# A change to a kernel

A Trainium2 kernel in Tile. Each change is traced through the code before it is run; then its result is given, and at the end why.

## The inputs

From the reference program:

~~~python
D_MODEL = 2048
BATCH = 1
SEQ = 256
DEPTH = 2
N_MIXERS = 3
HEAD_DIM = 64
ROPE_DIM = HEAD_DIM // 4
ROPE_THETA = 500000.0
NORM_EPS = 1e-5
A_HEADS = D_MODEL // HEAD_DIM
A_KV_HEADS = A_HEADS // 8
A_GROUP = A_HEADS // A_KV_HEADS
A_WIDTH = A_HEADS * HEAD_DIM
A_KV_WIDTH = A_KV_HEADS * HEAD_DIM
A_IN = 2 * A_WIDTH + 2 * A_KV_WIDTH
A_WINDOW = 128
A_QBLOCK = 128
B_HEADS = D_MODEL // HEAD_DIM
B_KV_GROUPS = 4
B_GROUP = B_HEADS // B_KV_GROUPS
B_WIDTH = B_HEADS * HEAD_DIM
B_KV_WIDTH = B_KV_GROUPS * HEAD_DIM
B_N_BRANCH = 3
B_IN = 2 * B_WIDTH + 6 * B_KV_WIDTH + B_N_BRANCH * B_HEADS
CMP_BLOCK = 32
CMP_STRIDE = 16
CMP_HIDDEN = 4 * HEAD_DIM
SLC_BLOCK = 64
SLC_TOPK = 16
B_WINDOW = 512
B_QBLOCK = 64
WIN_QBLOCK = 128
C_WIDTH = D_MODEL
C_IN = 4 * C_WIDTH
CONV_WIDTH = 3
N_A = (DEPTH + 2) // N_MIXERS
N_B = (DEPTH + 1) // N_MIXERS
N_C = DEPTH // N_MIXERS
kernel_name = "hybrid_swa_nsa_shortconv_trunk"
~~~

The reference program's inputs, by name, type and shape:

~~~text
x: float32 [1, 256, 2048]
positions: int32 [1, 256]
norm_w: float32 [2, 2048]
final_norm_w: float32 [2048]
a_w_in: float32 [1, 2048, 4608]
a_sinks: float32 [1, 32]
a_w_out: float32 [1, 2048, 2048]
b_w_in: float32 [1, 2048, 5728]
b_cmp_k_pos: float32 [1, 32, 64]
b_cmp_k_w1: float32 [1, 2048, 256]
b_cmp_k_w2: float32 [1, 256, 64]
b_cmp_v_pos: float32 [1, 32, 64]
b_cmp_v_w1: float32 [1, 2048, 256]
b_cmp_v_w2: float32 [1, 256, 64]
b_w_out: float32 [1, 2048, 2048]
c_w_in: float32 [0, 2048, 8192]
c_conv_w: float32 [0, 3, 2048]
c_w_out: float32 [0, 2048, 2048]
~~~

## The kernel

This version passes the check below.

~~~python
import heapq
import math
from collections import deque
from contextlib import ExitStack
import numpy as np
import concourse.bass as bass
import concourse.tile as tile
from concourse import mybir
from concourse._compat import with_exitstack
F32 = mybir.dt.float32
F32R = mybir.dt.float32r
I32 = mybir.dt.int32
AF = mybir.ActivationFunctionType
OP = mybir.AluOpType
AX = mybir.AxisListType
P = 128
D = 2048
KT = D // P
NT = 2
S = NT * P
NG = 4
HPG = 8
HD = 64
NB = 512
EPS = 1e-5
NEG = -3.0e38
FIRST, LAST = 1 << 20, -(1 << 20)
FLOOR = -1.0e38
NC_CMP = 15
CH = 256
KEYS_B = 2 * S + 16
INV_FREQ = [1.0, 0.1939227432012558, 0.03760603070259094, 0.007292664609849453,
            0.0014142135623842478, 0.00027424818836152554, 5.3182957344688475e-05,
            1.0313385246263351e-05]
MAGIC = 12582912.0
TWO_PI = (6.28125, 0.0019350051879882812, 3.019916050561733e-07)
def _sliced_shape(shape, idx):
    idx = idx if isinstance(idx, tuple) else (idx,)
    out, box, d = [], [], 0
    for i in idx:
        if i is None:
            out.append(1)
            continue
        n = shape[d]
        d += 1
        if isinstance(i, slice):
            r = range(*i.indices(n))
            out.append(len(r))
            box.append((r[0], r[-1] + 1))
        else:
            box.append((i, i + 1))
    return tuple(out) + tuple(shape[d:]), tuple(box)
def _rearranged_shape(shape, pattern, kw):
    def parse(side):
        groups, cur = [], None
        for tok in side.replace("(", " ( ").replace(")", " ) ").split():
            if tok == "(":
                cur = []
            elif tok == ")":
                groups.append(cur)
                cur = None
            elif cur is None:
                groups.append([tok])
            else:
                cur.append(tok)
        return groups
    lhs, rhs = (parse(s) for s in pattern.split("->"))
    size = dict(kw)
    for group, n in zip(lhs, shape):
        free = [a for a in group if a not in size]
        known = math.prod(size[a] for a in group if a in size)
        for a in free:
            size[a] = n // known
    return tuple(math.prod(size[a] for a in g) for g in rhs)
class View:
    def __init__(self, base, steps, shape, dtype, box):
        self.base, self.steps, self.shape, self.dtype, self.box = base, steps, tuple(shape), dtype, box
    def _with(self, step, shape=None, dtype=None, box=None):
        return View(self.base, self.steps + (step,), shape or self.shape, dtype or self.dtype, box or self.box)
    def __getitem__(self, idx):
        shape, box = _sliced_shape(self.shape, idx)
        return self._with(lambda a: a[idx], shape, box=None if self.steps else box)
    def rearrange(self, pattern, **kw):
        return self._with(lambda a: a.rearrange(pattern, **kw), _rearranged_shape(self.shape, pattern, kw))
    def bitcast(self, dt):
        return self._with(lambda a: a.bitcast(dt), dtype=dt)
    def to_broadcast(self, shape):
        return self._with(lambda a: a.to_broadcast(shape), shape)
    def strides(self, ap):
        return self._with(lambda a: bass.AP(tensor=a.tensor, offset=a.offset, ap=[a.ap[0]] + ap),
                          (self.shape[0],) + tuple(n for _, n in ap))
    def resolve(self):
        a = self.base.real()
        for step in self.steps:
            a = step(a)
        return a
class Tile(View):
    def __init__(self, plan, pool, shape, dtype, tag, name, bufs, psum):
        super().__init__(self, (), shape, dtype, None)
        self.pool, self.tag, self.name, self.bufs, self.psum = pool, tag, name, bufs, psum
        self.accesses, self.tile, self.left, self.made = [], None, 0, False
        ring = plan.rings.setdefault((id(pool), tag), [])
        self.before = ring[-1] if ring else None
        self.old = ring[-bufs] if len(ring) >= bufs else None
        ring.append(self)
    def real(self):
        if not self.made:
            if self.before is not None:
                self.before.real()
            self.made = True
            self.tile = self.pool.tile(list(self.shape), self.dtype, tag=self.tag, name=self.name, bufs=self.bufs)
        return self.tile
class Ring:
    def __init__(self, plan, pool, psum=False):
        self.plan, self.pool, self.psum = plan, pool, psum
    def tile(self, shape, dtype, name, tag=None, bufs=1):
        return Tile(self.plan, self.pool, shape, dtype, tag or name, name, bufs, self.psum)
class Engine:
    def __init__(self, plan, name, real):
        self.plan, self.name, self.real = plan, name, real
    def __getattr__(self, method):
        return lambda *args, **kw: self.plan.record(self, method, args, kw)
class Op:
    pass
def _overlap(a, b):
    return a is None or b is None or all(x[0] < y[1] and y[0] < x[1] for x, y in zip(a, b))
def _price(eng, method, args, kw, out, ins):
    n = math.prod(out.shape[1:]) if out is not None else 0
    if eng == "PE":
        lhs = args[1] if len(args) > 1 else kw["lhsT"]
        r = lhs.dtype == F32R
        if method == "transpose":
            return (out.shape[-1] * (1 if r else 2) / 2.4 + 2, 0)
        if r:
            return (max(n, 256) / 2.4 + 2, 0)
        return (n * (4 if out.shape[0] > 64 else 2) / 2.4 + 2, 0)
    if method == "dma_start":
        return (1050 if eng == "POOL" else 60, 2200)
    ptrs = sum(isinstance(kw.get(k), View) for k in ("scale", "bias", "scalar", "scalar1"))
    ptrs += sum(isinstance(a, View) and math.prod(a.shape[1:]) == 1 and n > 2 for a in args[1:])
    psum = any(v.base.psum for v in ins)
    if eng == "ACT":
        return (0.833 * n + (51 if psum else 93) + 93 * ptrs + (93 if "accum_out" in kw else 0), 0)
    if eng == "DVE":
        fast = method in ("tensor_copy", "tensor_scalar") and not psum
        m = max(n, *(math.prod(v.shape[1:]) for v in ins)) if ins else n / 2
        return ((0.52 if fast else 1.042) * m + 69 + 61 * ptrs + 10, 0)
    return (1.667 * n + 185 + (300 if kw.get("op") == OP.pow else 0), 0)
class Plan:
    LATENCY = {"PE": 220, "ACT": 150, "DVE": 150, "POOL": 150, "SP": 0}
    SLACK = {"PE": 400, "ACT": 0, "DVE": 0, "POOL": 0, "SP": 0}
    BYTES_NS = 350.0
    def __init__(self):
        self.rings, self.ops, self.early = {}, [], 0
    def record(self, eng, method, args, kw):
        operands = list(enumerate(args)) + list(kw.items())
        outs = [a for n, a in operands if isinstance(a, View) and n in (0, "out", "accum_out")]
        ins = [a for n, a in operands if isinstance(a, View) and n not in (0, "out", "accum_out")]
        op = Op()
        op.i, op.eng, op.early = len(self.ops), eng.name, self.early
        op.deps, op.order = set(), set()
        def emit():
            def real(a):
                return a.resolve() if isinstance(a, View) else a
            return getattr(eng.real, method)(*[real(a) for a in args], **{k: real(a) for k, a in kw.items()})
        op.emit = emit
        for vs, writes in ((ins, False), (outs, True)):
            for v in vs:
                b = v.base
                if not b.accesses:
                    if b.old is not None:
                        op.deps.update(a[0] for a in b.old.accesses)
                    if b.before is not None and b.before.accesses:
                        op.order.add(b.before.accesses[0][0])
                else:
                    op.order.add(b.accesses[0][0])
                for j, box, wrote, who in b.accesses:
                    if ((writes or wrote) and _overlap(v.box, box)) or (b.psum and who != eng.name):
                        op.deps.add(j)
        for vs, writes in ((ins, False), (outs, True)):
            for v in vs:
                v.base.accesses.append((op.i, v.box, writes, eng.name))
        op.bases = {id(v.base): v.base for v in ins + outs}.values()
        for b in op.bases:
            b.left += 1
        op.deps.discard(op.i)
        op.order.discard(op.i)
        big = [v for v in outs if v is not kw.get("accum_out")]
        op.cost, op.tail = _price(eng.name, method, args, kw, big[0] if big else None, ins)
        op.bytes = 0
        if method == "dma_start":
            v = (outs + ins)[0]
            op.bytes = 4 * math.prod(v.shape)
        self.ops.append(op)
        return op
    def order(self):
        ops = self.ops
        users = [[] for _ in ops]
        left = [0] * len(ops)
        ready = [0.0] * len(ops)
        for op in ops:
            left[op.i] = len(op.deps) + len(op.order)
            for d in op.deps:
                users[d].append((op.i, True))
            for d in op.order:
                users[d].append((op.i, False))
        free = dict.fromkeys(self.LATENCY, 0.0)
        waiting = {e: [] for e in free}
        able = {e: [] for e in free}
        events, dma_free = [0.0], 0.0
        for op in ops:
            if not left[op.i]:
                heapq.heappush(waiting[op.eng], (0.0, op.i))
        started = []
        while events:
            t = heapq.heappop(events)
            moved = True
            while moved:
                moved = False
                for e in free:
                    if free[e] > t:
                        continue
                    while waiting[e] and waiting[e][0][0] <= t:
                        i = heapq.heappop(waiting[e])[1]
                        heapq.heappush(able[e], (i - ops[i].early, i))
                    if not able[e]:
                        if waiting[e]:
                            heapq.heappush(events, waiting[e][0][0])
                        continue
                    i = heapq.heappop(able[e])[1]
                    op = ops[i]
                    op.start = t
                    end = t + op.cost
                    free[e] = end
                    if op.bytes:
                        dma_free = max(dma_free, end + 700) + op.bytes / self.BYTES_NS
                        end = dma_free + 1500
                    heapq.heappush(events, free[e])
                    started.append((t, i))
                    moved = True
                    for u, data in users[i]:
                        o = ops[u]
                        at = t
                        if data:
                            at = end + (0 if o.eng == op.eng and not op.bytes
                                        else self.LATENCY[op.eng] + self.SLACK[o.eng])
                        ready[u] = max(ready[u], at)
                        left[u] -= 1
                        if not left[u]:
                            heapq.heappush(waiting[o.eng], (ready[u], u))
                            heapq.heappush(events, max(t, ready[u]))
        assert len(started) == len(ops)
        self.length = max(op.start + op.cost for op in ops)
        return [ops[i] for _, i in started]
    def emit(self):
        for op in self.order():
            op.emit()
            for b in op.bases:
                b.left -= 1
                if not b.left:
                    b.tile = None
@with_exitstack
def trunk(ctx: ExitStack, tc: tile.TileContext, x, positions, norm_w, final_norm_w,
          a_w_in, a_sinks, a_w_out, b_w_in, kc_pos, kc_w1, kc_w2, vc_pos, vc_w1, vc_w2,
          b_w_out, consts, out):
    nc = tc.nc
    plan = Plan()
    PE, ACT, DVE, POOL, SP = (Engine(plan, n, e) for n, e in (
        ("PE", nc.tensor), ("ACT", nc.scalar), ("DVE", nc.vector), ("POOL", nc.gpsimd), ("SP", nc.sync)))
    sb = Ring(plan, ctx.enter_context(tc.tile_pool(name="sb", bufs=1)))
    pp = Ring(plan, ctx.enter_context(tc.tile_pool(name="pp", bufs=1, space=bass.MemoryType.PSUM)), psum=True)
    ctx.enter_context(tc.manual_schedule())
    def acc_bank(name):
        return pp.tile([P, NB], F32, tag="acc", name=name, bufs=3)
    def s_bank(name):
        return pp.tile([P, NB], F32, tag="s", name=name, bufs=2)
    def t_bank(name, dt=F32):
        return pp.tile([P, 4, P], dt, tag="t", name=name, bufs=2)
    def dram(ap, off, pattern):
        return bass.AP(tensor=ap.tensor, offset=ap.offset + off, ap=pattern)
    def copy(out, in_, scale=1.0):
        ACT.activation(out, in_, AF.Copy, scale=scale)
    pos_i = sb.tile([P, NT], I32, name="pos_i")
    POOL.dma_start(pos_i, dram(positions, 0, [[1, P], [P, NT]]))
    cst = sb.tile([P, P + 8], F32, name="cst")
    SP.dma_start(cst, dram(consts, 0, [[CW, P], [1, P + 8]]))
    ident = cst[:, 0:P]
    xt = [sb.tile([P, D], F32, name=f"x{t}") for t in range(NT)]
    for h in range(2):
        for t in range(NT):
            SP.dma_start(xt[t][:, h * 1024:(h + 1) * 1024],
                         dram(x, t * P * D + h * 1024, [[D, P], [1, 1024]]))
        if h == 0:
            nw = sb.tile([32, 512], F32, tag="q32", name="nw", bufs=2)[:, 0:P]
            SP.dma_start(nw, dram(norm_w, 0, [[P, 32], [1, P]]))
    sinks = sb.tile([P, 32], F32, name="sinks")
    POOL.dma_start(sinks, dram(a_sinks, 0, [[0, P], [1, 32]]))
    identr = sb.tile([P, P], F32R, name="identr")
    DVE.tensor_copy(identr, ident)
    nhalf = sb.tile([P, 1], F32, name="nhalf")
    DVE.memset(nhalf, -0.5)
    posf = sb.tile([P, NT], F32, name="posf")
    DVE.tensor_copy(posf, pos_i)
    ang = sb.tile([P, NT, 8], F32, name="ang")
    for t in range(NT):
        DVE.tensor_scalar(ang[:, t], cst[:, P:P + 8], posf[:, t:t + 1], None, op0=OP.mult)
    red = sb.tile([P, 2, NT, 8], F32, name="red")
    rnd = sb.tile([P, 2, NT, 8], F32, name="rnd")
    for i, shift in enumerate((0.0, 0.25)):
        DVE.tensor_scalar(rnd[:, i], ang, 1.0 / (2.0 * math.pi), shift, op0=OP.mult, op1=OP.add)
        DVE.tensor_scalar(rnd[:, i], rnd[:, i], MAGIC, None, op0=OP.add)
        DVE.tensor_scalar(rnd[:, i], rnd[:, i], -MAGIC, None, op0=OP.add)
        src = ang
        for c in TWO_PI:
            DVE.scalar_tensor_tensor(red[:, i], rnd[:, i], -c, src, op0=OP.mult, op1=OP.add)
            src = red[:, i]
        if i:
            DVE.tensor_scalar(red[:, i], red[:, i], math.pi / 2, None, op0=OP.add)
    lim = float(np.nextafter(np.float32(math.pi), np.float32(0)))
    DVE.tensor_scalar(red, red, lim, -lim, op0=OP.min, op1=OP.max)
    cs = sb.tile([P, NT, 2, 8], F32, name="cs")
    sn = sb.tile([P, NT, 2, 8], F32, name="sn")
    ACT.activation(sn[:, :, 1, :], red[:, 0], AF.Sin)
    ACT.activation(cs[:, :, 0, :], red[:, 1], AF.Sin)
    DVE.tensor_copy(cs[:, :, 1, :], cs[:, :, 0, :])
    DVE.tensor_scalar(sn[:, :, 0, :], sn[:, :, 1, :], -1.0, None, op0=OP.mult)
    mask = sb.tile([P, 4, P], F32, name="mask")
    mask_c = sb.tile([P, NT, 16], F32, name="mask_c")
    for m in (mask, mask_c):
        POOL.memset(m, 0.0)
    for m in (mask[:, 0], mask[:, 2]):
        POOL.affine_select(out=m, in_=m, pattern=[[-1, P]], compare_op=OP.is_ge, fill=NEG,
                           base=0, channel_multiplier=1)
    POOL.affine_select(out=mask[:, 3], in_=mask[:, 3], pattern=[[1, P]], compare_op=OP.is_ge,
                       fill=NEG, base=-1, channel_multiplier=-1)
    for t in range(NT):
        POOL.affine_select(out=mask_c[:, t], in_=mask_c[:, t], pattern=[[-16, 16]],
                           compare_op=OP.is_ge, fill=NEG, base=P * t - 31, channel_multiplier=1)
    mflat = mask.rearrange("p a b -> p (a b)")
    nsink = sb.tile([P, 32], F32, name="nsink")
    DVE.tensor_scalar(nsink, sinks, -1.0, None, op0=OP.mult)
    gT = sb.tile([P, 32], F32, name="gT")
    tb = t_bank("nwT")
    PE.transpose(tb[:, 0, 0:32], nw, ident[0:32, 0:32])
    copy(gT, tb[:, 0, 0:32])
    urgent, queue = deque(), deque()
    state = {"credit": 0.0, "rate": 0.0}
    flags = set()
    def run_one():
        if urgent:
            try:
                return next(urgent[0])
            except StopIteration:
                urgent.popleft()
                return 0.0
        if queue:
            try:
                return next(queue[0])
            except StopIteration:
                queue.popleft()
                return 0.0
        return None
    def background():
        state["credit"] = min(state["credit"] + state["rate"], 2 * state["rate"] + 200)
        while state["credit"] > 0:
            c = run_one()
            if c is None:
                state["credit"] = min(state["credit"], 0.0)
                return
            state["credit"] -= c
    def need(flag):
        while flag not in flags:
            c = run_one()
            assert c is not None, flag
    def new_hT():
        return (sb.tile([P, KT, S], F32R, tag="hT_hi", name="hT_hi"),
                sb.tile([P, KT, S], F32R, tag="hT_lo", name="hT_lo"))
    ssq = [sb.tile([P, NT, 4], F32, name=f"ssq{i}") for i in range(3)]
    rms = [sb.tile([P, NT], F32, name=f"r{i}") for i in range(3)]
    rq = [sb.tile([P, NT], F32, name=f"rq{i}") for i in range(2)]
    rh = [sb.tile([P, NT], F32, name=f"rh{i}") for i in range(2)]
    rbc = sb.tile([P, S], F32, name="rbc")
    def square(i, t, j):
        junk = sb.tile([P, NB], F32, tag="q32", name="junk", bufs=2)
        ACT.activation(junk, xt[t][:, j * NB:(j + 1) * NB], AF.Square, accum_out=ssq[i][:, t, j:j + 1])
    def rstd(i):
        ms = sb.tile([P, NT], F32, tag="ms", name="ms", bufs=2)
        DVE.tensor_reduce(ms, ssq[i], AX.X, OP.add)
        DVE.tensor_scalar(ms, ms, 1.0 / D, EPS, op0=OP.mult, op1=OP.add)
        POOL.tensor_tensor(out=rms[i], in0=ms, in1=nhalf.to_broadcast([P, NT]), op=OP.pow)
    def scales(i):
        rstd(i)
        DVE.tensor_scalar(rq[i], rms[i], HD ** -0.5, None, op0=OP.mult)
        DVE.tensor_scalar(rh[i], rms[i], 0.5, None, op0=OP.mult)
    def scale_rows(i):
        tb = t_bank("rbc")
        for t in range(NT):
            PE.transpose(tb[:, t, :], rh[i][:, t:t + 1].to_broadcast([P, P]), ident)
        copy(rbc, tb[:, 0:2, :].rearrange("p a b -> p (a b)"))
    def hT_col(i, hT, t, j):
        tb = t_bank("xT")
        for k in range(4):
            kt = 4 * j + k
            PE.transpose(tb[:, k, :], xt[t][:, kt * P:(kt + 1) * P], ident)
        for k in range(4):
            kt = 4 * j + k
            g = gT[:, i * KT + kt:i * KT + kt + 1]
            hi = hT[0][:, kt, t * P:(t + 1) * P]
            copy(hi, tb[:, k, :], scale=g)
            DVE.scalar_tensor_tensor(hT[1][:, kt, t * P:(t + 1) * P], tb[:, k, :], g, hi.bitcast(F32),
                                     op0=OP.mult, op1=OP.subtract)
    steps = []
    class Step:
        pass
    def load(st):
        raw = sb.tile([P, 1024], F32, tag="raw", name="raw", bufs=4)
        st.raw = raw
        st.dma(raw)
    def split(st):
        n = st.cols
        plan.early = FIRST
        st.hi = sb.tile([P, 1024], F32R, tag="w_hi", name="w_hi", bufs=3)
        st.lo = sb.tile([P, 1024], F32R, tag="w_lo", name="w_lo", bufs=3)
        copy(st.hi[:, 0:n], st.raw[:, 0:n])
        DVE.tensor_sub(st.lo[:, 0:n], st.raw[:, 0:n], st.hi[:, 0:n])
        plan.early = 0
    def w_dma(w, row0, nk, col0, ncol, width):
        def dma(raw):
            SP.dma_start(raw[:, 0:nk * ncol].rearrange("p (k n) -> p k n", k=nk),
                         dram(w, row0 * width + col0, [[width, P], [P * width, nk], [1, ncol]]))
        return dma
    def add_steps(w, width, col0, kind, act, post, before=None):
        blk = {}
        def mk(i):
            st = Step()
            st.cols = 1024
            st.dma = w_dma(w, i * 2 * P, 2, col0, NB, width)
            def half(b):
                if before:
                    before(i)
                hT = act()
                if i == 0:
                    blk[b] = acc_bank(f"acc{b}")
                ps = blk[b]
                for kk in range(2):
                    kt = 2 * i + kk
                    wh, wl = (w_[:, kk * NB:(kk + 1) * NB] for w_ in (st.hi, st.lo))
                    for pi, (ai, w_) in enumerate(((0, wh), (0, wl), (1, wh))):
                        first = kt == 0 and pi == 0
                        last = kt == KT - 1 and pi == 2
                        if kind == "tok":
                            plan.early = LAST
                            PE.matmul(ps, hT[ai][:, kt, b * P:(b + 1) * P], w_, start=first, stop=last)
                            plan.early = 0
                        else:
                            plan.early = LAST
                            for f in range(2):
                                fc = (2 * b + f) * P
                                PE.matmul(ps[:, f * S:(f + 1) * S], w_[:, fc:fc + P], hT[ai][:, kt, :],
                                          start=first and f == 0, stop=last, skip_group_check=True)
                            plan.early = 0
                if i == KT // 2 - 1:
                    post(b, ps)
            st.halves = [lambda: half(0), lambda: half(1)]
            return st
        for i in range(KT // 2):
            steps.append(mk(i))
    def rope(v, t, nh):
        tmp = sb.tile([P, 2, HPG, 16], F32, tag="rope", name="rope")
        a, b = tmp[:, 0, 0:nh, :], tmp[:, 1, 0:nh, :]
        def bc(tab, lo, n):
            return tab[:, t].rearrange("p a b -> p (a b)")[:, None, lo:lo + n].to_broadcast([P, nh, n])
        POOL.tensor_tensor(out=a, in0=v[:, :, 0:16], in1=bc(cs, 0, 16), op=OP.mult)
        POOL.tensor_tensor(out=b[:, :, 0:8], in0=v[:, :, 8:16], in1=bc(sn, 0, 8), op=OP.mult)
        POOL.tensor_tensor(out=b[:, :, 8:16], in0=v[:, :, 0:8], in1=bc(sn, 8, 8), op=OP.mult)
        POOL.tensor_tensor(out=v[:, :, 0:16], in0=a, in1=b, op=OP.add)
    qs = {}
    def post_q(layer, g):
        def post(t, ps):
            q32 = sb.tile([P, HPG, HD], F32, tag="q32", name="q32", bufs=2)
            copy(q32.rearrange("p h d -> p (h d)"), ps, scale=rq[layer][:, t:t + 1])
            rope(q32, t, HPG)
            s = sb.tile([P, HPG, 2, HD], F32R, tag="qs", name="qs", bufs=2)
            copy(s[:, :, 0, :], q32)
            DVE.tensor_sub(s[:, :, 1, :], q32, s[:, :, 0, :])
            qs[layer, g, t] = s
            flags.add(("q", layer, g, t))
        return post
    def q_transposed(layer, g, t):
        s = qs.pop((layer, g, t))
        qT = sb.tile([P, HPG, P], F32R, tag="qT", name="qT", bufs=2)
        for h in range(2):
            tb = t_bank("qT", F32R)
            for i in range(4):
                PE.transpose(tb[:, i, :], s[:, 4 * h + i].rearrange("p a d -> p (a d)"), identr)
            copy(qT[:, 4 * h:4 * h + 4, :], tb.bitcast(F32))
            yield 230.0
        return qT
    def key_stack(k32, n, name):
        s = sb.tile([P, 2, NG, 2, HD], F32R, tag="qs", name=name, bufs=2)
        src = k32[0:n, :, None, :].to_broadcast([n, NG, 2, HD])
        copy(s[0:n, 0], src)
        DVE.tensor_sub(s[0:n, 1], src, s[0:n, 0])
        return s
    def keys_to(kT, s, off):
        for hl in range(2):
            tb = t_bank("kT", F32R)
            for g in range(NG):
                PE.transpose(tb[:, g, :], s[:, hl, g].rearrange("p a d -> p (a d)"), identr)
            copy(kT[:, :, hl, off:off + P], tb.bitcast(F32))
            yield 230.0
    def post_kv(layer, kT, offs, vt):
        def post(t, ps):
            k32 = sb.tile([P, HPG, HD], F32, tag="q32", name="k32", bufs=2)[:, 0:NG]
            copy(k32.rearrange("p h d -> p (h d)"), ps[:, 0:256], scale=rms[layer][:, t:t + 1])
            DVE.tensor_scalar(vt()[:, t, :], ps[:, 256:512], rms[layer][:, t:t + 1], None, op0=OP.mult)
            rope(k32, t, NG)
            s = key_stack(k32, P, "kstack")
            urgent.append(keys_to(kT(), s, offs[t]))
        return post
    us = {}
    def post_z(layer, g):
        def post(b, ps):
            if b == 0:
                us[layer, g] = sb.tile([P, 4, S], F32, tag="u", name="u", bufs=2)
            u = us[layer, g][:, 2 * b:2 * b + 2, :]
            DVE.tensor_tensor(u, ps.rearrange("p (a b) -> p a b", a=2),
                              rbc[:, None, :].to_broadcast([P, 2, S]), op=OP.mult)
            th = sb.tile([P, 2, S], F32, tag="q32", name="th", bufs=2)
            ACT.activation(th, u, AF.Tanh)
            DVE.scalar_tensor_tensor(u, th, 1.0, u, op0=OP.add, op1=OP.mult)
            if b == 1:
                flags.add(("z", layer, g))
        return post
    def new_aT():
        return (sb.tile([P, KT, S], F32R, tag="aT_hi", name="aT_hi"),
                sb.tile([P, KT, S], F32R, tag="aT_lo", name="aT_lo"))
    def finalize(layer, g, t, pv, aT):
        while ("z", layer, g) not in flags:
            yield None
        u = us[layer, g][:, :, t * P:(t + 1) * P]
        DVE.tensor_tensor(u, u, pv, op=OP.mult)
        hi = aT[0][:, 4 * g:4 * g + 4, t * P:(t + 1) * P]
        copy(hi, u)
        DVE.tensor_sub(aT[1][:, 4 * g:4 * g + 4, t * P:(t + 1) * P], u, hi)
        flags.add(("a", layer, g, t))
        yield 0.0
    def evac(i, out, in_):
        if i % 2:
            DVE.tensor_copy(out, in_)
        else:
            copy(out, in_)
    def pt_tile():
        return sb.tile([P, 4, P], F32, tag="pt", name="pt", bufs=4)
    def pv_pair(pv, v, pts, first, last):
        for par in range(2):
            PE.matmul(pv[par * HD:(par + 1) * HD], v, pts[par], start=first, stop=last)
    def a_scores(g, t, kT, qT, par, sm, nm, den):
        n = (t + 1) * P
        mk = mflat[:, 2 * P:2 * P + n]
        k0 = P - t * P
        per = NB // n
        for i0 in range(0, 4, per):
            ps = s_bank("s")
            for i in range(i0, i0 + per):
                o = ps[:, (i - i0) * n:(i - i0 + 1) * n]
                for hl in range(2):
                    PE.matmul(o, qT[:, 2 * i + par, :], kT[:, g, hl, k0:k0 + n], start=hl == 0, stop=hl == 1)
            for i in range(i0, i0 + per):
                h = g * HPG + 2 * i + par
                DVE.tensor_tensor_reduce(out=sm[0][:, i, 0:n], in0=ps[:, (i - i0) * n:(i - i0 + 1) * n], in1=mk,
                                         scale=-1.0, scalar=nsink[:, h:h + 1], op0=OP.add, op1=OP.min,
                                         accum_out=nm[:, i:i + 1])
                ACT.activation(sm[0][:, i, 0:n], sm[0][:, i, 0:n], AF.Exp, scale=-1.0,
                               bias=nm[:, i:i + 1], accum_out=den[:, i:i + 1])
            yield 220.0 * per
        es = sb.tile([P, 4], F32, tag="es", name="es", bufs=2)
        h0 = g * HPG + par
        DVE.tensor_tensor(es, nm, sinks[:, h0:h0 + 7:2], op=OP.add)
        ACT.activation(es, es, AF.Exp)
        DVE.tensor_tensor(den, den, es, op=OP.add)
        DVE.reciprocal(den, den)
        POOL.tensor_tensor(out=sm[0][:, :, 0:n], in0=sm[0][:, :, 0:n],
                           in1=den[:, :, None].to_broadcast([P, 4, n]), op=OP.mult)
        yield 0.0
    def p_transposed(sms, br, off, k):
        pts = []
        for par in range(2):
            tb = t_bank("pT")
            for i in range(4):
                PE.transpose(tb[:, i, :], sms[par][br][:, i, off:off + P], ident)
            pt = pt_tile()
            evac(par + k, pt, tb)
            pts.append(pt)
            yield 440.0
        return pts
    def sm_tile():
        return sb.tile([P, 4, S], F32, tag="sm", name="sm", bufs=4)
    def pv_blocks(sms, blocks, pv, close):
        prev = None
        for k, (br, off, v) in enumerate(blocks):
            pts = yield from p_transposed(sms, br, off, k)
            if prev:
                pv_pair(pv, *prev, prev_first, False)
                yield 900.0
            prev, prev_first = (v, pts), k == 0
        pv_pair(pv, *prev, prev_first, close)
        yield 900.0
    def zip_pieces(a, b):
        live = [x_ for x_ in (a, b) if x_ is not None]
        while live:
            for x_ in list(live):
                try:
                    yield next(x_)
                except StopIteration:
                    live.remove(x_)
    def pv_bank():
        return pp.tile([P, 4, P], F32, tag="pv", name="pv", bufs=1)
    def a_front(g, t, kT, box):
        while ("q", 0, g, t) not in flags:
            yield None
        qT = yield from q_transposed(0, g, t)
        sms = []
        for par in range(2):
            sm = [sm_tile()]
            nm = sb.tile([P, 4], F32, tag="nm", name="nm", bufs=4)
            den = sb.tile([P, 4], F32, tag="den", name="den", bufs=4)
            yield from a_scores(g, t, kT, qT, par, sm, nm, den)
            sms.append(sm)
        box.append(sms)
    def a_back(g, t, vt, sms, aT):
        pv = pv_bank()
        gs = slice(g * HD, (g + 1) * HD)
        yield from pv_blocks(sms, [(0, i * P, vt[:, t - i, gs]) for i in range(t + 1)], pv, True)
        yield from finalize(0, g, t, pv, aT)
    def pipeline(units, front, back):
        prev = None
        for u in units + [None]:
            box = []
            fr = front(*u, box) if u else None
            bk = back(*prev[0], prev[1]) if prev else None
            yield from zip_pieces(fr, bk)
            prev = (u, box[0]) if u else None
    A_IN = a_w_in.shape[2]
    hT0 = new_hT()
    kTA = sb.tile([P, NG, 2, KEYS_B], F32R, tag="kT", name="kTA")
    vA = sb.tile([P, NT, NG * HD], F32, tag="va", name="vA")
    aTA = new_aT()
    def first_block(i):
        if i not in first_done:
            first_done.add(i)
            j = i // 2 + 1
            if j < 4:
                hT_col(0, hT0, i % 2, j)
            for t, jj in {0: [(0, 0), (0, 1)], 1: [(1, 0), (1, 1)], 2: [(0, 2), (0, 3)], 3: [(1, 2), (1, 3)]}.get(i, []):
                square(0, t, jj)
            if i == 4:
                scales(0)
            if i == 5:
                scale_rows(0)
    first_done = set()
    add_steps(a_w_in[0], A_IN, 2048, "tok", lambda: hT0,
              post_kv(0, lambda: kTA, (P, 0), lambda: vA), before=first_block)
    for g in range(NG):
        add_steps(a_w_in[0], A_IN, g * NB, "tok", lambda: hT0, post_q(0, g))
        add_steps(a_w_in[0], A_IN, 2560 + g * NB, "feat", lambda: hT0, post_z(0, g))
    nA = len(steps)
    hT1 = []
    def out_before(layer):
        def before(i):
            for t in range(NT):
                need(("a", layer, i // 2, t))
        return before
    def hT_gen(j):
        for t in range(NT):
            hT_col(1, hT1[0], t, j)
            yield 440.0
        flags.add(("hT", j))
        if j == 3:
            scales(1)
            yield 0.0
            scale_rows(1)
            yield 220.0
    def post_out_a(j):
        def post(t, ps):
            cols = slice(j * NB, (j + 1) * NB)
            DVE.tensor_tensor(xt[t][:, cols], ps, xt[t][:, cols], op=OP.add)
            square(1, t, j)
            if t == NT - 1:
                if not hT1:
                    hT1.append(new_hT())
                urgent.append(hT_gen(j))
        return post
    for j in range(4):
        add_steps(a_w_out[0], D, j * NB, "tok", lambda: aTA, post_out_a(j),
                  before=out_before(0) if j == 0 else None)
    nA_out = len(steps)
    B_IN = b_w_in.shape[2]
    hT_b = lambda: hT1[0]
    lay = {}
    def b_tiles():
        lay["kT"] = sb.tile([P, NG, 2, KEYS_B], F32R, tag="kT", name="kTB")
        lay["vs"] = sb.tile([P, NT, NG * HD], F32, tag="va", name="vs")
        lay["vw"] = sb.tile([P, NT, NG * HD], F32, tag="vw", name="vw")
        lay["kc"] = [room(NG * P).rearrange("p (g u) -> p g u", g=NG) for _ in range(2)]
        lay["vbd"] = sb.tile([P, NG, P], F32R, tag="vbd", name="vbd")
        lay["gate"] = sb.tile([P, NT, 3, 32], F32, tag="gate", name="gate")
        DVE.memset(lay["kT"][:, :, :, 271:272].bitcast(F32), 0.0)
        DVE.memset(lay["vbd"].bitcast(F32), 0.0)
    def kc_gen(t, s):
        for kind in range(2):
            tb = t_bank("kcT")
            for g in range(NG):
                PE.transpose(tb[:, g, :], s[:, kind * NG + g].rearrange("p a d -> p (a d)"), ident)
            for par in range(2):
                rows = slice(par * HD, (par + 1) * HD)
                evac(par, lay["kc"][kind][rows, :, t * HD:(t + 1) * HD], tb[rows, :, par::2])
            yield 440.0
        if t == NT - 1:
            for kind in range(2):
                yield from mlp_inputs(kind)
    def post_kc(t, ps):
        if t == 0:
            b_tiles()
        s = sb.tile([P, 2 * NG, 2, HD], F32, tag="qs", name="kcdup", bufs=2)
        DVE.tensor_scalar(s, ps.rearrange("p (a d) -> p a d", d=HD)[:, :, None, :].to_broadcast([P, 2 * NG, 2, HD]),
                          rms[1][:, t:t + 1], None, op0=OP.mult)
        urgent.append(kc_gen(t, s))
    mlp = {}
    POS = {0: kc_pos, 1: vc_pos}
    W1 = {0: kc_w1, 1: vc_w1}
    W2 = {0: kc_w2, 1: vc_w2}
    def room(n, rows=P):
        o = mlp["used"]
        mlp["used"] += n
        return mlp["room"][0:rows, o:o + n]
    def mlp_loads():
        mlp["X"] = sb.tile([P, KT * S], F32R, tag="aT_hi", name="X")
        mlp["room"] = sb.tile([P, KT * S], F32, tag="aT_lo", name="room")
        mlp["used"] = 0
        for kind in range(2):
            mlp["pos", kind] = room(P, KT)
            POOL.dma_start(mlp["pos", kind], dram(POS[kind], 0, [[P, KT], [1, P]]))
            mlp["w2", kind] = room(2 * HD).rearrange("p (a d) -> p a d", a=2)
            POOL.dma_start(mlp["w2", kind], dram(W2[kind], 0, [[HD, P], [P * HD, 2], [1, HD]]))
        mlp["fold"] = room(60, 122)
        POOL.dma_start(mlp["fold"], dram(consts, P + 8, [[CW, 122], [1, 60]]))
        mlp["sel"] = room(NG * HD, 60).rearrange("p (a d) -> p a d", a=NG)
        POOL.dma_start(mlp["sel"], dram(consts, P + 68, [[CW, 60], [HD, NG], [1, HD]]))
    def mlp_inputs(kind):
        tb = t_bank("posT")
        PE.transpose(tb[:, 0, 0:KT], mlp["pos", kind], ident[0:KT, 0:KT])
        X = mlp["X"][:, kind * 2048:kind * 2048 + KT * 122].rearrange("p (k m) -> p k m", k=KT)
        posT = tb[:, 0, 0:KT]
        copy(X[:, :, 60], posT)
        DVE.tensor_sub(X[:, :, 121], posT, X[:, :, 60])
        kcT = lay["kc"][kind]
        for g in range(NG):
            src = kcT[:, g, :].strides([[1, KT], [8, NC_CMP]])
            hi = X[:, :, g * NC_CMP:(g + 1) * NC_CMP]
            copy(hi, src)
            DVE.tensor_sub(X[:, :, 61 + g * NC_CMP:61 + (g + 1) * NC_CMP], src, hi)
            if g % 2:
                yield 60.0
        mlp["X", kind] = X
        flags.add(("X", kind))
        yield 0.0
    def mlp_tail(kind, ps):
        H = room(CH)
        copy(H[0:122], ps[0:122, 0:CH])
        yield 0.0
        tb = t_bank("hid")
        for ut in range(2):
            PE.matmul(tb[:, ut, 0:60], H[0:122, ut * P:(ut + 1) * P], mlp["fold"], start=True, stop=True)
        xg, x3 = (room(120).rearrange("p (a b) -> p a b", a=2) for _ in range(2))
        copy(xg, tb[:, 0:2, 0:60])
        DVE.tensor_tensor(x3, xg, xg, op=OP.mult)
        DVE.tensor_scalar(x3, x3, 0.044715, 1.0, op0=OP.mult, op1=OP.add)
        DVE.tensor_tensor(x3, x3, xg, op=OP.mult)
        ACT.activation(x3, x3, AF.Tanh, scale=math.sqrt(2.0 / math.pi))
        DVE.tensor_scalar(xg, xg, 0.5, None, op0=OP.mult)
        DVE.scalar_tensor_tensor(xg, x3, 1.0, xg, op0=OP.add, op1=OP.mult)
        yield 220.0
        yield 0.0
        tb = t_bank("cmp")
        for ut in range(2):
            PE.matmul(tb[0:60, 0, 0:HD], xg[:, ut, :], mlp["w2", kind][:, ut, :], start=ut == 0, stop=ut == 1)
        c32 = room(HD, 60)
        copy(c32, tb[0:60, 0, 0:HD])
        yield 220.0
        if kind == 0:
            s = sb.tile([P, 1024], F32R, tag="qs", name="cstack", bufs=2)[0:60, 0:256].rearrange(
                "p (a b d) -> p a b d", a=2, b=2)
            src = c32[:, None, :].to_broadcast([60, 2, HD])
            copy(s[:, 0], src)
            DVE.tensor_sub(s[:, 1], src, s[:, 0])
            yield 0.0
            tb = t_bank("ckT", F32R)
            for hl in range(2):
                PE.transpose(tb[:, hl, 0:60], s[:, hl].rearrange("p a d -> p (a d)"), identr[0:60, 0:60])
            for hl in range(2):
                copy(lay["kT"][:, :, hl, 256:271],
                     tb[:, hl, 0:60].bitcast(F32).rearrange("p (g c) -> p g c", g=NG))
            yield 110.0
            flags.add("kcmp")
        else:
            yield 0.0
            tb = t_bank("vsel")
            for g in range(NG):
                for b in range(2):
                    PE.matmul(tb[b * HD:(b + 1) * HD, g, 0:HD], mlp["sel"][:, g, :], c32, start=True, stop=True)
            vh = sb.tile([P, 1024], F32R, tag="qs", name="vh", bufs=2)[:, 0:256].rearrange("p (g d) -> p g d", g=NG)
            copy(vh, tb[:, :, 0:HD])
            for b in range(2):
                for hl in range(2):
                    rows = slice(b * HD + hl * 32, b * HD + hl * 32 + 32)
                    o = lay["vbd"][rows, :, b * HD:(b + 1) * HD]
                    if hl == 0:
                        copy(o, vh[rows].bitcast(F32))
                    else:
                        DVE.tensor_sub(o, tb[rows, :, 0:HD], vh[rows])
            yield 900.0
            flags.add("vcmp")
    def add_mlp(kind):
        box = {}
        def mk(i):
            st = Step()
            st.cols = 1024
            st.dma = w_dma(W1[kind][0], i * 4 * P, 4, 0, CH, CH)
            def half(b):
                if i == 0 and b == 0:
                    need(("X", kind))
                    box["ps"] = acc_bank("mlp")
                X = mlp["X", kind]
                ps = box["ps"]
                for kk in (2 * b, 2 * b + 1):
                    kt = 4 * i + kk
                    for pi, w_ in enumerate((st.hi, st.lo)):
                        PE.matmul(ps[0:122, 0:CH], X[:, kt, :], w_[:, kk * CH:(kk + 1) * CH],
                                  start=kt == 0 and pi == 0, stop=kt == KT - 1 and pi == 1)
                if i == 3 and b == 1:
                    urgent.append(mlp_tail(kind, ps))
            st.halves = [lambda: half(0), lambda: half(1)]
            return st
        for i in range(4):
            steps.append(mk(i))
    def gate_gen(g32):
        tb = t_bank("gate")
        for t in range(NT):
            PE.transpose(tb[:, t, 0:96], g32[:, t * P:(t + 1) * P], ident[0:96, 0:96])
        for t in range(NT):
            o = lay["gate"][:, t].rearrange("p a b -> p (a b)")
            ACT.activation(o, tb[:, t, 0:96], AF.Tanh, scale=rh[1][:, t:t + 1])
        DVE.tensor_scalar(lay["gate"], lay["gate"], 0.5, 0.5, op0=OP.mult, op1=OP.add)
        flags.add("gate")
        yield 220.0
    def add_gates():
        box = {}
        def mk(i):
            st = Step()
            st.cols = 8 * 96
            st.dma = w_dma(b_w_in[0], i * 8 * P, 8, 3584, 96, B_IN)
            def half(b):
                if i == 0 and b == 0:
                    box["ps"] = acc_bank("gates")
                ps, hT = box["ps"], hT_b()
                for kk in range(4 * b, 4 * b + 4):
                    kt = 8 * i + kk
                    wh, wl = (w_[:, kk * 96:(kk + 1) * 96] for w_ in (st.hi, st.lo))
                    for pi, (ai, w_) in enumerate(((0, wh), (0, wl), (1, wh))):
                        PE.matmul(ps[0:96, 0:S], w_, hT[ai][:, kt, :], start=kt == 0 and pi == 0,
                                  stop=kt == KT - 1 and pi == 2)
                if i == 1 and b == 1:
                    g32 = room(S, 96)
                    copy(g32, ps[0:96, 0:S])
                    urgent.append(gate_gen(g32))
            st.halves = [lambda: half(0), lambda: half(1)]
            return st
        for i in range(2):
            steps.append(mk(i))
    def b_before(i):
        if i % 2 == 0:
            need(("hT", i // 2))
    def b_add(col, kind, post, before=None):
        add_steps(b_w_in[0], B_IN, col, kind, hT_b, post, before=before)
    aTB = []
    b_add(2048, "tok", post_kc, before=b_before)
    b_add(2560, "tok", post_kv(1, lambda: lay["kT"], (128, 0), lambda: lay["vs"]))
    add_mlp(0)
    b_add(3072, "tok", post_kv(1, lambda: lay["kT"], (272, 400), lambda: lay["vw"]))
    add_mlp(1)
    add_gates()
    for g in range(NG):
        b_add(g * NB, "tok", post_q(1, g))
        b_add(3680 + g * NB, "feat", post_z(1, g))
    nB = len(steps)
    def b_scores(g, t, qT, par, sm, nm, den, sc):
        kT = lay["kT"]
        for i in range(4):
            h = 2 * i + par
            if t == 0:
                spans = [(128, 272)]
            else:
                spans = [(0, 272), (272, 256)]
            banks = []
            for off, n in spans:
                ps = s_bank("s")
                banks.append(ps)
                for hl in range(2):
                    PE.matmul(ps[:, 0:n], qT[:, h, :], kT[:, g, hl, off:off + n], start=hl == 0, stop=hl == 1)
            if t == 0:
                parts = [(banks[0][:, 0:P], mflat[:, 0:P]), (banks[0][:, 144:272], mflat[:, 0:P])]
                pc = banks[0][:, P:P + 16]
            else:
                parts = [(banks[0][:, 0:S], mflat[:, 0:S]), (banks[1][:, 0:S], mflat[:, P:P + S])]
                pc = banks[0][:, S:S + 16]
            n = (t + 1) * P
            for br, (src, mk) in enumerate(parts):
                DVE.tensor_tensor_reduce(out=sm[br][:, i, 0:n], in0=src, in1=mk, scale=-1.0, scalar=-NEG,
                                         op0=OP.add, op1=OP.min, accum_out=nm[:, br, i:i + 1])
                if br == 0:
                    DVE.tensor_tensor(sc[:, h, :], pc, mask_c[:, t, :], op=OP.add)
                ACT.activation(sm[br][:, i, 0:n], sm[br][:, i, 0:n], AF.Exp, scale=-1.0,
                               bias=nm[:, br, i:i + 1], accum_out=den[:, br, i:i + 1])
            yield 230.0 * len(spans)
        DVE.reciprocal(den, den)
        h0 = g * HPG + par
        DVE.tensor_tensor(den, den, lay["gate"][:, t, 1:3, h0:h0 + 7:2], op=OP.mult)
        n = (t + 1) * P
        for br in range(2):
            eng = POOL if br else DVE
            eng.tensor_tensor(out=sm[br][:, :, 0:n], in0=sm[br][:, :, 0:n],
                              in1=den[:, br, :, None].to_broadcast([P, 4, n]), op=OP.mult)
        yield 0.0
    def cmp_softmax(g, t, sc):
        mx = sb.tile([P, HPG], F32, tag="mx", name="mx")
        DVE.tensor_reduce(mx, sc, AX.X, OP.max)
        DVE.tensor_scalar(mx, mx, FLOOR, None, op0=OP.max)
        DVE.tensor_tensor(sc, sc, mx[:, :, None].to_broadcast([P, HPG, 16]), op=OP.subtract)
        ACT.activation(sc, sc, AF.Exp)
        DVE.tensor_reduce(mx, sc, AX.X, OP.add)
        DVE.tensor_scalar(mx, mx, 1e-30, None, op0=OP.max)
        DVE.reciprocal(mx, mx)
        DVE.tensor_tensor(mx, mx, lay["gate"][:, t, 0, g * HPG:(g + 1) * HPG], op=OP.mult)
        POOL.tensor_tensor(out=sc, in0=sc, in1=mx[:, :, None].to_broadcast([P, HPG, 16]), op=OP.mult)
        pc = sb.tile([P, HPG, 2, 2, 16], F32R, tag="pc", name="pc")
        src = sc[:, :, None, :].to_broadcast([P, HPG, 2, 16])
        copy(pc[:, :, :, 0, :], src)
        DVE.tensor_sub(pc[:, :, :, 1, :], src, pc[:, :, :, 0, :])
        return pc
    def b_front(g, t, box):
        while ("q", 1, g, t) not in flags or "kcmp" not in flags or "gate" not in flags:
            yield None
        qT = yield from q_transposed(1, g, t)
        sms = []
        sc = sb.tile([P, HPG, 16], F32, tag="sc", name="sc", bufs=2)
        for par in range(2):
            sm = [sm_tile() for _ in range(2)]
            nm = sb.tile([P, 2, 4], F32, tag="nmb", name="nmb", bufs=4)
            den = sb.tile([P, 2, 4], F32, tag="denb", name="denb", bufs=4)
            yield from b_scores(g, t, qT, par, sm, nm, den, sc)
            sms.append(sm)
        pc = cmp_softmax(g, t, sc)
        yield 0.0
        box.append((sms, pc))
    def b_back(g, t, ctx_):
        sms, pc = ctx_
        if not aTB:
            aTB.append(new_aT())
        while "vcmp" not in flags:
            yield None
        gs = slice(g * HD, (g + 1) * HD)
        vs, vw = lay["vs"], lay["vw"]
        if t == 0:
            blocks = [(0, 0, vs[:, 0, gs]), (1, 0, vw[:, 0, gs])]
        else:
            blocks = [(0, 0, vs[:, 1, gs]), (0, P, vs[:, 0, gs]), (1, 0, vw[:, 0, gs]), (1, P, vw[:, 1, gs])]
        pv = pv_bank()
        yield from pv_blocks(sms, blocks, pv, False)
        tb = t_bank("pcT", F32R)
        for i in range(4):
            PE.transpose(tb[:, i, :], pc[:, 2 * i:2 * i + 2].rearrange("p a b c d -> p (a b c d)"), identr)
        pcT = sb.tile([P, 4, P], F32R, tag="pt", name="pcT", bufs=4)
        copy(pcT, tb.bitcast(F32))
        yield 230.0
        yield 0.0
        PE.matmul(pv.rearrange("p a b -> p (a b)"), lay["vbd"][:, g, :], pcT.rearrange("p a b -> p (a b)"),
                  start=False, stop=True)
        yield 220.0
        yield from finalize(1, g, t, pv, aTB[0])
    gf = {}
    def post_out_b(j):
        def post(t, ps):
            cols = slice(j * NB, (j + 1) * NB)
            if not gf:
                gf["t"] = sb.tile([P, KT * S], F32, tag="hT_hi", name="gf")[:, 0:D]
                POOL.dma_start(gf["t"], dram(final_norm_w, 0, [[0, P], [1, D]]))
            DVE.tensor_tensor(xt[t][:, cols], ps, xt[t][:, cols], op=OP.add)
            square(2, t, j)
            POOL.tensor_tensor(out=xt[t][:, cols], in0=xt[t][:, cols], in1=gf["t"][:, cols], op=OP.mult)
        return post
    for j in range(4):
        add_steps(b_w_out[0], D, j * NB, "tok", lambda: aTB[0], post_out_b(j),
                  before=out_before(1) if j == 0 else None)
    units = [(g, t) for g in range(NG) for t in range(NT)]
    queue.append(pipeline(units, lambda g, t, box: a_front(g, t, kTA, box),
                          lambda g, t, sms: a_back(g, t, vA, sms, aTA)))
    n = len(steps)
    AHEAD, LOADS = 2, 4
    for i, st in enumerate(steps):
        st.idx = i
    for i in range(min(LOADS, n)):
        load(steps[i])
    for t in range(NT):
        hT_col(0, hT0, t, 0)
    for i in range(AHEAD):
        split(steps[i])
    rates = [(0, 450.0), (nA, 900.0), (nA + 8, 600.0), (nA_out, 700.0), (nB, 1200.0)]
    for i, st in enumerate(steps):
        for start, r in rates:
            if i == start:
                state["rate"] = r
        if i == nA_out:
            mlp_loads()
        if i == nA + 8:
            queue.append(pipeline(units, b_front, b_back))
        if i + LOADS < n:
            load(steps[i + LOADS])
        if i + AHEAD < n:
            split(steps[i + AHEAD])
        for h in st.halves:
            h()
            background()
    rstd(2)
    for h in range(2):
        for t in range(NT):
            v = xt[t][:, h * 1024:(h + 1) * 1024]
            if t == 0:
                DVE.tensor_scalar(v, v, rms[2][:, t:t + 1], None, op0=OP.mult)
            else:
                copy(v, v, scale=rms[2][:, t:t + 1])
            SP.dma_start(dram(out, t * P * D + h * 1024, [[D, P], [1, 1024]]), v)
    plan.emit()
CW = P + 8 + 60 + NG * HD
def _consts():
    c = np.zeros((P, CW), np.float32)
    c[:, 0:P] = np.eye(P, dtype=np.float32)
    c[:, P:P + 8] = np.asarray(INV_FREQ, np.float32)
    fold = c[:, P + 8:P + 68]
    for m in range(60):
        fold[m, m] = 1.0
        fold[61 + m, m] = 1.0
    fold[60, :] = 1.0
    fold[121, :] = 1.0
    sel = c[:, P + 68:].reshape(P, NG, 4, 16)
    for g in range(NG):
        for j in range(NC_CMP):
            sel[g * NC_CMP + j, g, :, j] = 1.0
    return c
_INS = ["x", "positions", "norm_w", "final_norm_w", "a_w_in", "a_sinks", "a_w_out", "b_w_in",
        "b_cmp_k_pos", "b_cmp_k_w1", "b_cmp_k_w2", "b_cmp_v_pos", "b_cmp_v_w1", "b_cmp_v_w2", "b_w_out"]
def kernel(**inputs):
    import concourse.bacc as _bacc
    from concourse.bass_utils import run_bass_kernel_spmd as _run
    nc = _bacc.Bacc("TRN2", target_bir_lowering=False, num_devices=1)
    arrays, args = {}, []
    data = {name: np.ascontiguousarray(inputs[name]) for name in _INS}
    data["consts"] = _consts()
    for name, a in data.items():
        arrays[f"in_{name}"] = a
        args.append(nc.dram_tensor(f"in_{name}", a.shape, mybir.dt.from_np(a.dtype), kind="ExternalInput").ap())
    args.append(nc.dram_tensor("out_0", (1, S, D), F32, kind="ExternalOutput").ap())
    with tile.TileContext(nc) as tc:
        trunk(tc, *args)
    r = _run(nc, [arrays], core_ids=[0])
    return r.results[0]["out_0"]
~~~

## The check

Each version is built for the chip and then run in the instruction-level simulator with its race detector on. The run must end, and the outputs must be finite and agree with the reference within bounds. A version can fail by a data race, a semaphore race, a deadlock, NaN or inf, wrong values, a read of memory that it has not written, or a refusal by the build. The simulator fills memory that was never written with NaN and refuses most reads of bytes that still belong to an earlier tile. Tile gives a tile its slot at its first write; tiles of one tag take their slots in the order in which the code first writes them, while other ready work may be reordered; a deadlock over slots is found when the kernel is built. The race detector takes semaphore waits and drains, with what follows from them, as order. Queue order serves between TensorE's matmuls and transposes, except in the row-tile case below; on another engine it does not order a compute instruction's write after an earlier compute instruction's read, whatever the distance. It also counts as data races, when nothing orders them, two engines on one PSUM bank and 32-partition quadrant, reads included; two matmuls from different row tiles of one tiling mode into one bank and quadrant; and two Pool instructions in which different Q7 cores both read or both write the same 16 partitions, the cores being counted from each operand's start partition. A wait on an engine's compute instruction covers its earlier compute instructions. Most reads of SBUF or PSUM bytes last written under another tensor's name are refused, padding included.

## Change 1, to the kernel above

~~~diff
--- before.py
+++ after.py
@@ -148,7 +148,7 @@
     return (1.667 * n + 185 + (300 if kw.get("op") == OP.pow else 0), 0)
 class Plan:
     LATENCY = {"PE": 220, "ACT": 150, "DVE": 150, "POOL": 150, "SP": 0}
-    SLACK = {"PE": 400, "ACT": 0, "DVE": 0, "POOL": 0, "SP": 0}
+    SLACK = {"PE": 0, "ACT": 0, "DVE": 0, "POOL": 0, "SP": 0}
     BYTES_NS = 350.0
     def __init__(self):
         self.rings, self.ops, self.early = {}, [], 0
~~~

### Trace

1. The diff has one hunk. `SLACK["PE"]` in `Plan` goes from 400 to 0. It touches no shape, index, tag, `bufs` count, bank or operand. It enters only `at = end + (... self.LATENCY[op.eng] + self.SLACK[o.eng])` in `order()`, so it alters the order in which `emit()` issues the recorded ops under `tc.manual_schedule()`.

2. Does the recorded program change? `record` runs during tracing, before `plan.emit()`. The pacing in `background()` uses `state["rate"]` and the yielded constants (230.0, 440.0, 900.0), not `SLACK`. The op list, `deps` and `order` sets are identical in both versions.

3. What moves: a TensorE op fed by an ACT op ending at 1000 was ready at 1000+150+400 = 1550 and is now ready at 1150. One fed by a DMA was ready at end+0+400 from SP and is now ready at end. TensorE to TensorE gives `at = end` in both. Transposes and score matmuls therefore slot in earlier among the projection matmuls, which carry `plan.early = LAST` and sort last in `able`.

4. Can a consumer be emitted before its producer? An op reaches `waiting` only at `if not left[u]`, and `left[u] -= 1` runs after the producer is appended to `started`. The emitted list is a topological order for any slack. The overlap test covers write after write, read after write and write after read: `(writes or wrote) and _overlap(v.box, box)`. Rearranged views keep the first slice's box or get None, and None overlaps everything.

5. Can a slot be reused too early, or the ring deadlock? Take tag `"s"`, `bufs=2`. Tile 0 and tile 1 have no `old`. Tile 2 has `old = ring[-2]`, tile 0, and its first access takes `op.deps.update(a[0] for a in b.old.accesses)`. The same holds for a middle tile n against n-2 and for the last. Later accesses follow the first through `op.order.add(b.accesses[0][0])`, and first writes in a tag keep order through `b.before.accesses[0][0]`.

6. The dependence in step 5 covers only accesses recorded before the new tile's first access. Are any recorded later? For `"pt"`, `bufs=4`: block k=0 takes tiles 0,1, k=1 takes 2,3, then `pv_pair(pv, *prev, ...)` reads 0,1 before k=2 writes 4,5. `pcT` follows the closing `pv_pair`. For `"raw"`, `bufs=4`: `load(i+4)` reuses raw i, read by `split(i)` at iteration i-2. For `w_hi`, `bufs=3`: `split(i+2)` reuses step i-1's tile, whose halves were recorded at iteration i-1. For `"t"`, `bufs=2`: each bank's transposes and evacuation lie between two yields, as in `q_transposed` and `keys_to`. Each old tile's readers precede the reuse in the emitted order.

7. Can `Tile.real()` allocate out of turn? It calls `self.before.real()` first, which could create an unwritten predecessor. An edge to `before` is missing only when `before.accesses` was empty at record time. In `b_front`, `sm = [sm_tile() for _ in range(2)]` writes br 0 before br 1, so the edge exists. `kTA`, `vA` and `aTA` have no predecessor in their tags.

8. PSUM accumulation: can reordering put a `start=True` after an accumulating matmul in the same bank? The Trainium skill, PSUM — Partial Sum Buffer, states that the first-matmul flag clears the written bits of the whole bank on the quadrants written. In the `"feat"` blocks, `start=first and f == 0` is the tile's first access, and the f=1 matmuls on columns 256:512 follow it through the `order` edge. Each column half chains by overlap.

9. In `a_scores` at t=0, n=128 and per=4: four groups on columns 0:128 up to 384:512, each with `start=hl == 0`, boxes disjoint. An interleaving of group 1's start between group 0's hl=0 and hl=1 would lose a partial sum. All eight matmuls read the same `qT` tile. The first access waits for the old bank; hl=1 of group 0 becomes ready at that op's end, exactly when TensorE frees. `able` is filled with everything ready at t and pops by lowest index, so hl=1 of group 0 goes first, provided its `kT[:, g, 1]` input is ready. That input is shared by every group's hl=1 and was written by `keys_to` many steps earlier. `qT` heads `2*i+par` for i=0,1 come from the first copy and for i=2,3 from the later one, so lower groups are never ready later. At t=1, per=2, the same holds.

10. `pv_pair` writes partitions 0:64 and 64:128, different quadrants, each chained by its own box. The closing `vbd` matmul uses a rearranged view with no box and follows all. In `mlp_tail`, the `hid` and `vsel` matmuls are `start=True, stop=True` singles, independent of order.

11. Two engines on one bank: `b.psum and who != eng.name` orders them in the plan, and Tile derives waits from the emitted order. SBUF and PSUM totals are unchanged.

12. No fault is certain. The riskiest access is the paired score matmuls sharing one `"s"` bank, kept adjacent by `heapq.heappush(able[e], (i - ops[i].early, i))`. The version should pass with only its timing altered.

Verdict before the run: it passes the check (chance of passing: 90 in 100).

### Result

The version deadlocked.

~~~text
DeadlockException: Deadlock detected!
Tile raw_5702 (needed by I-5703, InstDMACopy from kernel.py::165) is waiting for a slot of tag 'raw' (without tag= or offset=, a tile's tag is its name) of pool 'sb' (bufs=4); all of that tag's slots are held by raw_5429, raw_5475, raw_5564, raw_5617.
Tile sm_5667 (needed by I-5668, InstCustomDveAnt from kernel.py::165) is waiting for a slot of tag 'sm' (without tag= or offset=, a tile's tag is its name) of pool 'sb' (bufs=4); all of that tag's slots are held by sm_5493, sm_5542, sm_5575, sm_5656.
Tile s_5674 (needed by I-5675, InstMatmult from kernel.py::165) is waiting for a slot of tag 's' (without tag= or offset=, a tile's tag is its name) of pool 'pp' (bufs=2); all of that tag's slots are held by s_5650, s_5670.
If the tiles on a line above must be live at the same time, raise bufs= for their tag or give some of them another tag.
  line 1073, in kernel: with tile.TileContext(nc) as tc:
~~~

## Trying a fix

sm_5667 waits while sm_5493, sm_5542, sm_5575 and sm_5656 hold all four slots. I-5668, its DVE writer, likely also reads s_5650; then s_5674's matmul cannot start, and TensorE likely has the transposes freeing an old sm queued behind it. raw_5702 waits downstream. In layer B, zip_pieces lets b_front record new sm writes at its third piece, while b_back records the old br 1 reads only from its third block. Record copies b.old.accesses at the first access, so those later reads give no edge; pc, with bufs=1, has the same gap. SLACK 0 let score matmuls overtake the reads. It is enough here that every access of the old tile precede the new tile's first. Adding the edges in order(), after recording, covers every tag.

~~~diff
--- before.py
+++ after.py
@@ -196,4 +196,8 @@
     def order(self):
         ops = self.ops
+        for ring in self.rings.values():
+            for b in ring:
+                if b.old is not None and b.accesses:
+                    ops[b.accesses[0][0]].deps.update(a[0] for a in b.old.accesses)
         users = [[] for _ in ops]
         left = [0] * len(ops)
~~~

Each tile's first access now follows all accesses of the tile bufs places before it, late ones included, so the emitted order never asks for a slot whose readers come afterwards. SLACK for PE stays 0; tags, buffer counts and space totals are unchanged. The new edges may point to ops recorded later, so a cycle would trip the len(started) assertion. Old reads in b_back do not use the new sm or pc, which makes that unlikely; a reordered PSUM group remains a smaller risk. Chance of passing: 85 in 100.

The patched version passed the check.

The run confirms that the patched order builds and passes; it was not run on a chip. It does not separate the `sm` edges from those for `pc` or other tags. The patch cures the fault and keeps `SLACK` at 0; the loop covers every tag, and the first access to a reused slot loses only the freedom to precede the old tile's accesses. The copy in `record` is now redundant. The try's "only from its third block" is false for `t == 0`: there branch 1 is the second block.

## Why change 1 failed

The rule comes from the code and the message: a slot frees only after all accesses of its tile, including those recorded after the new tile's first access. `tc.manual_schedule()` makes each engine issue its instructions in the emitted order, so work emitted behind a blocked instruction on its engine cannot free the slot for it.

`b_front` takes all four `sm` slots per unit, two for each `par`, so each new tile reuses a slot of the previous unit, whose `b_back` is interleaved by `zip_pieces`.

The gap stands in the passing kernel too. There the 400 slack likely delayed the score matmuls enough for the transposes to be emitted first (not run). Collecting `b.old.accesses` in `order()`, where it is complete, turns that timing into an edge.

On a chip. The build stops while the instructions are being ordered, so no program exists and nothing reaches a chip.

The trace in hindsight. Step 6 asked the deciding question, "Are any recorded later?", tested `pt`, `raw`, `w_hi` and `t`, and closed with "Each old tile's readers precede the reuse in the emitted order." That sentence is false for `sm`, which the step never listed. It assumed that four checked tags stood for all of them.

Step 7 quoted `sm = [sm_tile() for _ in range(2)]` but checked only write order. Counting 2 × 2 = 4 tiles per unit against `bufs=4`, then stepping `zip_pieces(fr, bk)` by pieces, shows the gap. The front writes both `par` 0 tiles in its third piece. After a `t=1` unit, the back first reads branch 1 in its sixth piece. With that edge missing, only modelled timing ordered the pair, and `SLACK` changes that timing.

The counts in steps 3, 5 and 9 hold. Step 12's "The version should pass" is false; its "No fault is certain" and its ranking rest on step 6; the run of the patched version showed no second fault.

To carry over. When a change can alter the order that a planner emits, its timing constants included, check every ring tag for accesses of the old tile recorded after the new tile's first access, and whether an edge, not only modelled timing, puts them before it. Start with tags where one pipelined unit takes all `bufs` slots while the previous unit's reads are interleaved with it.
